# A change to a kernel

A Trainium2 kernel in raw Bass. Each change is traced through the code before it is run; then its result is given, and at the end why.

## The inputs

From the reference program:

~~~python
D_MODEL = 1024
BATCH = 1
SEQ = 256
DEPTH = 2
GRID_W = 64
ROPE_THETA = 10000.0
NORM_EPS = 1e-6
Q_BLOCK = 128
GDN_HEADS = 4
GDN_DK = 128
GDN_DV = 128
GDN_CONV = 5
GDN_CHUNK = 64
DIFF_HEADS = 4
DIFF_DQK = 64
DIFF_DV = 2 * DIFF_DQK
GQA_HEADS = 8
GQA_KV = 2
GQA_DH = 64
N_BRANCH = 3
GDN_W = GDN_HEADS * GDN_DV
DIFF_W = DIFF_HEADS * DIFF_DV
GQA_W = GQA_HEADS * GQA_DH
GDN_QKV = GDN_HEADS * (2 * GDN_DK + GDN_DV)
IN_SIZES = (
    GDN_QKV,
    GDN_W,
    2 * GDN_HEADS,
    2 * GDN_HEADS,
    DIFF_HEADS * 2 * DIFF_DQK,
    DIFF_HEADS * 2 * DIFF_DQK,
    DIFF_W,
    GQA_HEADS * GQA_DH,
    GQA_KV * GQA_DH,
    GQA_KV * GQA_DH,
    N_BRANCH * D_MODEL,
)
IN_COLS = sum(IN_SIZES)
N_GROUPS = 4
EXPERTS_PER_GROUP = 8
N_EXPERTS = N_GROUPS * EXPERTS_PER_GROUP
TOPK = 2
EXPERT_FF = 512
MOE_BLOCK = 256
kernel_name = 'hybrid_gdn_diff_axialgqa_hiermoe_encoder'
~~~

The reference program's inputs, by name, type and shape:

~~~text
x: float32 [1, 256, 1024]
attn_norm_w: float32 [2, 1024]
w_in: float32 [2, 1024, 7440]
gdn_conv_w: float32 [2, 5, 1536]
gdn_a_log: float32 [2, 2, 4]
gdn_dt_bias: float32 [2, 2, 4]
gdn_norm_w: float32 [2, 128]
diff_lambda: float32 [2, 4, 64]
diff_norm_w: float32 [2, 128]
gqa_q_norm_w: float32 [2, 64]
gqa_k_norm_w: float32 [2, 64]
w_branch_a: float32 [2, 512, 1024]
w_branch_b: float32 [2, 512, 1024]
w_branch_c: float32 [2, 512, 1024]
w_out: float32 [2, 1024, 1024]
ffn_norm_w: float32 [2, 1024]
router_group_w: float32 [2, 1024, 4]
router_group_b: float32 [2, 4]
router_expert_w: float32 [2, 1024, 32]
router_expert_b: float32 [2, 32]
expert_w_gate: float32 [2, 32, 1024, 512]
expert_w_up: float32 [2, 32, 1024, 512]
expert_w_down: float32 [2, 32, 512, 1024]
final_norm_w: float32 [1024]
~~~

## The kernel

This version passes the check below. Parts that the changes do not touch are left out, as marked.

~~~python
import concourse.bass as bass
from concourse import mybir
from contextlib import ExitStack
import math
F32 = mybir.dt.float32
F32R = mybir.dt.float32r
BF16 = mybir.dt.bfloat16
I32 = mybir.dt.int32
ALU = mybir.AluOpType
ACT = mybir.ActivationFunctionType
AX = mybir.AxisListType
P = 128
D_MODEL = 1024
SEQ = 256
NT = SEQ // P
KC = D_MODEL // P
# ... lines 17 to 20 left out
N_EXPERTS = 32
# ... lines 22 to 24 left out
CAP = 32
ROUTER = 8 + 32
ROUNDS = SEQ // CAP
SETS = 3
# ... lines 29 to 31 left out
C_Q, C_Z, C_BA, C_DQ, C_DK, C_DV, C_CQ, C_CKV, C_GATE = 0, 1536, 2048, 2064, 2576, 3088, 3600, 4112, 4368
RING = 6
UNITS = 5
U_CQ, U_CKV, U_DQ, U_DK, U_DV, U_GQ, U_GK, U_GV, U_Z = range(9)
ORDER = (2, 1, 0)
U_GATE0, U_BRANCH, U_GATE1 = (9, 12, 15), (11, 13, 16), (10, 14, 17)
U_OUT = 18
N_FIXED = 20
K_IDENT, K_ONES, K_UF, K_UB, K_SF, K_SB = (128 * n for n in range(6))
# ... lines 41 to 52 left out
def shape_constants():
# ... lines 54 to 63 left out
    cols = np.arange(32)
    c[:, K_SAME:K_SAME + HEADS] = part[:, None] == np.arange(HEADS)
    c[:, K_UNIT:K_UNIT + 32] = row[:, None] == cols
    for d in range(2):
        for n in range(LEVELS):
            s = 1 << n
            first = cols[(cols >> n & 1) == d]
            second = (row >> n & 1) != d
            if n == 0:
                pair = (row[:, None] >> 1 == cols >> 1) & ((row & 1) == d)[:, None] & ((cols & 1) != d)
# ... lines 74 to 100 left out
def encoder_trunk(nc, x, attn_norm_w, w_in, gdn_conv_w, gdn_a_log, gdn_dt_bias, gdn_norm_w, diff_lambda, diff_norm_w,
# ... lines 102 to 107 left out
    def sb(name, cols, dt=F32):
        start_of[name] = (nc.sbuf_base + 31) // 32 * 32
        return top.enter_context(nc.sbuf_tensor(name, [P, cols], dt))
    def rounded(name, tensor, at, *dims):
        t = nc.alloc_sbuf_tensor_at(name, [P, math.prod(dims)], F32R, offset=start_of[tensor] + 4 * at)
        return view(t, 0, *dims)
# ... lines 114 to 119 stand in the diff
    par = sb("par", 1320)
    small = sb("small", 768)
    nbi = sb("nbi", N_EXPERTS, I32)
    ps = [top.enter_context(nc.psum_tensor(f"ps{i}", [P, 512], F32)) for i in range(8)]
    def view(t, at, *dims):
# ... lines 125 to 130 left out
    ident = cst[:, K_IDENT:K_IDENT + P]
# ... lines 132 to 140 left out
    X = view(x_sb, 0, NT, D_MODEL)
    HT = view(hT, 0, KC, SEQ)
    XN = view(xn, 0, NT, D_MODEL)
# ... lines 144 to 158 left out
    KV_BA = 256 + 16
    convrows = param(128)
    assert p_at[0] <= 1320
# ... lines 162 to 183 left out
    emask, etop = tiny(NT, N_EXPERTS), tiny(NT, 8)
    e1, esum, w01 = tiny(NT), tiny(NT), tiny(NT, 2)
    assert s_at[0] <= 768, s_at[0]
# ... lines 187 to 190 left out
    assigned_bf = exact[:, 2 * P:2 * P + NT * N_EXPERTS].rearrange("p (t e) -> p t e", t=NT)
    hot = view(arena, 2880, 5, NT, N_EXPERTS)
# ... lines 193 to 196 left out
    nbf = view(arena, 3296, N_EXPERTS)
    over = view(arena, 3328, N_EXPERTS, 8)
    jend, jstart = view(arena, 3584, N_EXPERTS), view(arena, 3616, N_EXPERTS)
    jf = view(arena, 3648, 2)
    jcmp = view(arena, 3652, 2, N_EXPERTS)
# ... lines 202 to 218 left out
    QT, KT = view(arena, 8960, HEADS, SEQ), view(arena, 9984, HEADS, SEQ)
# ... lines 220 to 240 left out
    HT_hi, HT_lo = rounded("hT_high", "ring", SPARE, KC, SEQ), rounded("hT_low", "hT", 0, KC, SEQ)
    w_hi = rounded("w_high", "arena", 8704, 4, 512)
    early_w_hi = rounded("early_w_high", "ring", SPARE + 2048, 4, 512)
    mergedT_hi, mergedT_lo = rounded("merged_high", "hT", 0, KC, SEQ), rounded("merged_low", "arena", 0, KC, SEQ)
    o_w_hi = rounded("o_w_high", "arena", 2048, 3, 512)
    b_w_hi = rounded("b_w_high", "arena", 13056, 4, 512)
    w_lo = [rounded(f"w_low{n}", "ring", n * 4096, 4096) for n in range(UNITS)]
    yT_hi = [rounded(f"yT_high{n}", "arena", 1024 * n, HEADS, SEQ) for n in range(3)]
    yT_lo = [rounded(f"yT_low{n}", "arena", at, HEADS, SEQ) for n, at in enumerate((3072, 11040, 15136))]
    merged = view(arena, 13088, NT, D_MODEL)
# ... lines 251 to 254 left out
    xg = view(arena, 576, KC, CAP)
# ... lines 256 to 258 left out
    junk = view(arena, 0, NT, D_MODEL)
    spread_sb = view(arena, 2048, SEQ)
    fin = view(xn, 0, NT, D_MODEL)
    fw = view(arena, 1792, D_MODEL)
    def slot(u):
        return ring[:, (u % UNITS) * 4096:(u % UNITS + 1) * 4096]
    def expert_slot(n):
        return ring[:, n * 4096:(n + 1) * 4096] if n < RING else view(arena, 3872 + (n - RING) * 4096, 4096)
    def unit8(u):
        return slot(u).rearrange("p (c n) -> p c n", c=8)
# ... lines 269 to 271 left out
    def sem(name):
        if name not in names:
            names[name] = top.enter_context(nc.semaphore(name))
        return names[name]
    def sem_again(name, old):
        names[name] = sem(old)
        return names[name]
    landed = [sem(f"unit_landed{n}") for n in range(UNITS)]
    used_at = {}
    (m_sel, m_gathered, m_rows, m_turned, m_xg, m_tw, m_selwT, m_gu, m_sg, m_hid, m_hid_turned, m_hidT, m_down, m_y,
     m_end, m_scattered, m_chain, m_jobs, m_jobs_turned) = (
# ... lines 283 to 289 stand in the diff
                pool.sem_clear(names[name])
    p_columns, p_early, p_late = sem("column_params_landed"), sem("early_params_landed"), sem("late_params_landed")
    def units_of(n):
        return len(range(n, N_FIXED, UNITS))
    def unit_landed(eng, l, u):
        eng.wait_ge(landed[u % UNITS], 16 * (l * units_of(u % UNITS) + u // UNITS + 1))
    def load_unit(sp, l, u):
        if u >= UNITS:
            sp.wait_ge(*used_at[u - UNITS])
        cols = {U_DQ: C_DQ, U_DK: C_DK, U_DV: C_DV, U_CQ: C_CQ, U_GQ: C_Q, U_GK: C_Q + 512, U_GV: C_Q + 1024, U_Z: C_Z}
        for k, b in enumerate(ORDER):
            cols[U_GATE0[k]] = C_GATE + b * D_MODEL
            cols[U_GATE1[k]] = C_GATE + b * D_MODEL + 512
        if u in U_BRANCH:
            w = (w_branch_a, w_branch_b, w_branch_c)[ORDER[U_BRANCH.index(u)]]
            src = w[l:l + 1].rearrange("o (c p) n -> p (o c) n", p=P)
            dst = slot(u).rearrange("p (c n) -> p c n", c=4)
        elif u == U_CKV:
            src = w_in[l:l + 1, :, C_CKV:C_CKV + 256].rearrange("o (c p) n -> p (o c) n", c=KC)
            dst = unit8(u)[:, :, 0:256]
        elif u >= U_OUT:
            n = u - U_OUT
            src = w_out[l:l + 1, :, n * 512:(n + 1) * 512].rearrange("o (c p) n -> p (o c) n", c=KC)
            dst = unit8(u)
        else:
            src = w_in[l:l + 1, :, cols[u]:cols[u] + 512].rearrange("o (c p) n -> p (o c) n", c=KC)
            dst = unit8(u)
        sp.dma_start(dst, src).then_inc(landed[u % UNITS], 16)
        if u == U_CKV:
            sp.dma_start(unit8(u)[:, :, 256:KV_BA], w_in[l:l + 1, :, C_BA:C_BA + 16].rearrange("o (c p) n -> p (o c) n", c=KC)).then_inc(p_early, 16)
    def last_unit(n):
        return max(u for u in range(N_FIXED) if u % UNITS == n)
    def load_early(sp, l):
        one = slice(l, l + 1)
        for dst, src in (
# ... lines 325 to 327 left out
        ):
            sp.dma_start(dst, src).then_inc(p_columns, 16)
    def load_more(sp, l):
        one = slice(l, l + 1)
        for dst, src in (
            (qn_w, gqa_q_norm_w[one].broadcast_to([P, 64])),
            (kn_w, gqa_k_norm_w[one].broadcast_to([P, 64])),
        ):
            sp.dma_start(dst, src).then_inc(p_early, 16)
    def load_late(sp, l):
        one = slice(l, l + 1)
        for dst, src in (
# ... lines 340 to 346 left out
            (rw[:, :, 8:ROUTER], router_expert_w[one].rearrange("o (c p) n -> p (o c) n", c=KC)),
            (rb[:, 0:N_GROUPS], router_group_b[one].broadcast_to([P, N_GROUPS])),
            (rb[:, 8:ROUTER], router_expert_b[one].broadcast_to([P, N_EXPERTS])),
        ):
            sp.dma_start(dst, src).then_inc(p_late, 16)
# ... lines 352 to 358 stand in the diff
        src = w[bass.ds(l * N_EXPERTS + e, 1)].rearrange("o p c f -> p o c f")
        sp.dma_start(dst, src).then_inc(m_land[n], 16)
    def chain(eng, s):
        count = [0]
        def link(ins):
            count[0] += 1
            ins.then_inc(s, 1)
            eng.wait_ge(s, count[0])
# ... lines 367 to 375 left out
    def roots(pool, asked, given, args):
        for n, a in enumerate(args):
# ... lines 378 to 382 left out
    z_sq, z_asked, z_root, z_w, z_out, z_y = (sem("z_" + n) for n in ("squares", "root_asked", "root", "gain", "stored", "y"))
    s_x, s_ident, s_cst = (top.enter_context(nc.semaphore(n)) for n in ("x_landed", "identity_landed", "constants_landed"))
    m_x = sem("m_x_written")
    a_squares, a_asked, a_root, a_spread, a_turned, a_convt, a_gain, a_ht = (
        sem("a_" + n) for n in ("squares", "root_asked", "root", "root_spread", "turned", "columns_turned", "gain", "hT"))
    a_banks, spread = ps[4:8], ps[3][:, 0:SEQ]
# ... lines 389 to 394 stand in the diff
    def gdn_columns(i, low=False):
        unit = w_lo[(U_GQ + i // HEADS) % UNITS].rearrange("p (c n) -> p c n", c=KC) if low else unit8(U_GQ + i // HEADS)
        return unit[:, :, i % HEADS * DH:(i % HEADS + 1) * DH]
    def gdn_high(act, l, i):
# ... lines 399 to 401 left out
    def gdn_low(pool, i):
        pool.wait_ge(d_hi, i + 1)
        pool.tensor_tensor(gdn_columns(i, low=True), gdn_columns(i), g_hi[i % 4].bitcast(F32), ALU.subtract).then_inc(d_lo, 1)
    streamed_b = (U_CQ, U_CKV, U_DQ, U_DK, U_DV)
    items = [(u, t) for u in streamed_b for t in range(NT)]
    roped = 8
    chunks_b = [(u, j, KV_BA if u == U_CKV else 512) for u in streamed_b for j in range(KC)]
    used_at.update({u: (b_used, KC * (n + 1)) for n, u in enumerate(streamed_b)})
    def product_done(i):
        return b_used, KC * (i // NT + 1)
    def x_ready(eng, l):
        if l == 0:
            eng.wait_ge(s_x, 16)
        else:
            eng.wait_ge(m_x, 4)
    def project_sync(sp, l):
        if l == 0:
            sp.dma_start(cst[:, 0:P], consts[:, 0:P]).then_inc(s_ident, 16)
            sp.dma_start(cst[:, K_HALF:K_ALL], consts[:, K_HALF:K_ALL]).then_inc(s_ident, 16)
            sp.dma_start(X, x.rearrange("b (t p) d -> p (b t) d", p=P)).then_inc(s_x, 16)
# ... lines 422 to 425 left out
            for u in range(1, UNITS):
                load_unit(sp, l, u)
            load_late(sp, l)
        for u in range(UNITS, UNITS + 5):
# ... lines 430 to 432 left out
    def project_tensor(pe, l):
        pe.wait_ge(s_ident, 32)
        x_ready(pe, l)
        for c in range(KC):
            for t in range(NT):
                ins = pe.transpose(a_banks[c // 2][:, (c % 2) * SEQ + t * P:(c % 2) * SEQ + (t + 1) * P],
                                   X[:, t, c * P:(c + 1) * P], ident)
            if c % 2:
                ins.then_inc(a_turned, 1)
            if c == 3:
                pe.wait_ge(p_columns, 16 * 3 * (l + 1))
                pe.transpose(ps[2][:, 0:76], convrows[0:76], ident[0:76, 0:76]).then_inc(a_convt, 1)
        pe.wait_ge(a_root, 1)
        for t in range(NT):
            ins = pe.matmul(spread[:, t * P:(t + 1) * P], bcast(rstd[:, t:t + 1], [P, P]), ident, start=True, stop=True)
        ins.then_inc(a_spread, 1)
        def heads(i):
# ... lines 450 to 452 left out
            for j in range(2 if items[i][0] == U_CKV else HEADS):
                ins = pe.transpose(ps[4 + i % 2][:, j * P:(j + 1) * P], rope_b[:, i % 2, j * P:(j + 1) * P], ident)
            ins.then_inc(b_turned, 1)
        for q, (u, c, cols) in enumerate(chunks_b):
            n = q // KC
            if c == 0 and n >= 2:
# ... lines 459 to 465 stand in the diff
                pe.matmul(bank, HT_hi[:, c, tok], w, start=(c == 0), stop=False)
                pe.matmul(bank, HT_hi[:, c, tok], w_low, start=False, stop=False)
                ins = pe.matmul(bank, HT_lo[:, c, tok], w, start=False, stop=(c == KC - 1))
            ins.then_inc(b_used, 1)
# ... lines 470 to 472 left out
    def project_scalar(act, l):
# ... lines 474 to 479 left out
        def heads_out(i):
            u, t = items[i]
            dst = {U_DQ: dqT, U_DK: dkT, U_CQ: cqT, U_CKV: ckT}[u]
            nh = 2 if u == U_CKV else HEADS
            act.wait_ge(b_turned, i + 1)
            act.activation(dst[:, :, t * P:(t + 1) * P],
# ... lines 486 to 489 left out
        def w_high(q):
            u, c, cols = chunks_b[q]
            if c == 0:
                unit_landed(act, l, u)
                if u == U_CKV:
# ... lines 495 to 497 left out
            act.activation(b_w_hi[:, q % 4, 0:cols], unit8(u)[:, c, 0:cols], ACT.Copy).then_inc(b_hi, 1)
        x_ready(act, l)
        act.activation(junk[:, 0], X[:, 0], ACT.Square, accum_out=ss[:, 0:1]).then_inc(a_squares, 1)
# ... lines 501 to 514 left out
        for q, (u, c, cols) in enumerate(chunks_b):
# ... lines 516 to 532 left out
    def project_vector(v, l):
        link = chain(v, b_chain)
        ask, got = root_asker(v, b_asked, b_root)
        def rope(i):
# ... lines 537 to 554 left out
            else:
# ... lines 556 to 564 left out
                if u == U_CKV:
                    v.tensor_copy(cv[:, t], src[:, 128:256])
                    v.tensor_copy(bar[:, t], src[:, 256:KV_BA])
                link(v.tensor_reduce(hss[:, 0:nh], squares[:, i % 2, 0:nh * 64].rearrange("p (h d) -> p h d", d=64), AX.X, ALU.add))
# ... lines 569 to 597 left out
        def low(j):
            v.wait_ge(b_hh, j + 1)
            v.tensor_tensor(HT_lo[:, 2 * j:2 * j + 2], HT[:, 2 * j:2 * j + 2], HT_hi[:, 2 * j:2 * j + 2].bitcast(F32),
                            ALU.subtract).then_inc(b_hl, 1)
        def w_low(q):
            u, c, cols = chunks_b[q]
            v.wait_ge(b_hi, q + 1)
            v.tensor_tensor(w_lo[u % UNITS][:, c * 512:c * 512 + cols], unit8(u)[:, c, 0:cols], b_w_hi[:, q % 4, 0:cols].bitcast(F32),
                            ALU.subtract).then_inc(b_lo, 1)
        x_ready(v, l)
        v.tensor_tensor_reduce(junk[:, 1], X[:, 1], X[:, 1], 1.0, 0.0, ALU.mult, ALU.add, accum_out=ss[:, 1:2]).then_inc(a_squares, 1)
        v.wait_ge(a_squares, NT)
        v.tensor_scalar(rstd, ss, 1.0 / D_MODEL, EPS, ALU.mult, ALU.add).then_inc(a_asked, 1)
# ... lines 611 to 623 left out
        low(1)
        scaled(2)
        w_low(2)
        scaled(3)
        w_low(3)
# ... lines 629 to 635 stand in the diff
    def project_pool(pool, l):
        pool.wait_ge(s_ident, 32)
        roots(pool, a_asked, a_root, [rstd])
        for j in (2, 3):
            pool.wait_ge(b_hh, j + 1)
            pool.tensor_tensor(HT_lo[:, 2 * j:2 * j + 2], HT[:, 2 * j:2 * j + 2], HT_hi[:, 2 * j:2 * j + 2].bitcast(F32),
                               ALU.subtract).then_inc(b_hlp, 1)
        if l == 0:
            pool.wait_ge(s_cst, 16)
            pool.tensor_copy(strict_bf, strict[0])
            pool.tensor_copy(ones_bf, ones)
# ... lines 647 to 652 stand in the diff
    with nc.Block() as block:
        @block.sync
        def _(sp):
            project_sync(sp, 0)
# ... lines 657 to 668 left out
    for l in range(depth):
        g_ffn = g_ffns[l % 2]
        c_score, c_max, c_exp, c_prob = sem("c_scores"), sem("c_max"), sem("c_exp"), sem("c_probs")
        c_turned, c_pT, c_pv, c_y, c_chain = (sem("c_" + n) for n in ("turned", "probsT", "pv", "y", "chain"))
        d_fill, d_empty, d_conv, d_silu, d_sq, d_norm = (sem("d_" + n) for n in ("fill", "empty", "conv", "silu", "squares", "norm"))
        d_asked, d_root = sem("d_root_asked"), sem("d_root")
# ... lines 675 to 682 stand in the diff
            return fills_at[kind, g, 1] + 1
        f_hi, f_lo, f_used = (sem("f_" + n) for n in ("w_high", "w_low", "w_used"))
        f_sq_b, f_sq, f_yn, f_on, f_zc, f_zs, f_ya, f_t, f_yh, f_yl, f_sig, f_m, f_chain = (
            sem("f_" + n) for n in ("squares_b", "squares", "y_normed", "o_normed", "z_copied", "z_silu", "ya", "turned", "yT_high", "yT_low", "gates",
                                    "merged", "chain"))
        f_asked, f_root = sem("f_root_asked"), sem("f_root")
        streamed = [u for u in range(U_Z, U_OUT)]
        chunks = [(u, j) for u in streamed for j in range(8)]
        ended = {u: 8 * n + 7 for n, u in enumerate(streamed)}
        EARLY = 16
        used_at.update({u: (f_used, q + 1) for u, q in ended.items()})
        def chunk(u, j, low=False):
            at = (j % 4) * 1024 + j // 4 * 512 if u in U_BRANCH else j * 512
            return (w_lo[u % UNITS] if low else slot(u))[:, at:at + 512]
# ... lines 697 to 700 left out
        tok = (qtok, ktok, vtok)
        used_at.update({U_GQ + g: (d_fill, filled("proj", g)) for g in range(3)})
        with nc.Block() as block:
            @block.sync
            def _(sp):
                for u in range(UNITS + 5, UNITS + 8):
                    load_unit(sp, l, u)
            @block.tensor
            def _(pe):
# ... lines 710 to 719 left out
                def turn(s, m, f):
# ... lines 721 to 723 left out
                    for t in range(NT):
                        for kt in range(NT):
                            ins = pe.transpose(ps[4][:, kt * SEQ + t * P:kt * SEQ + (t + 1) * P],
                                               probs[:, s % 2, m, t, kt * P:(kt + 1) * P], ident)
# ... lines 728 to 741 left out
                def fill(kind, g, w):
# ... lines 743 to 746 left out
                    if kind == "proj":
# ... lines 748 to 755 left out
                    elif kind == "tok":
                        pe.wait_ge(d_silu, g + 1)
                        for h in range(HEADS):
                            ins = pe.transpose(bank[:, h * DH:(h + 1) * DH], conv[:, g % 2, h, w * P:(w + 1) * P], ident)
                    else:
                        pe.wait_ge(d_norm, g + 1)
                        for h in range(HEADS):
                            ins = pe.transpose(bank[:, h * P:(h + 1) * P], tok[g][:, w, h], ident)
# ... lines 764 to 767 left out
                for s in range(STEPS):
                    for piece in pieces[s]:
# ... lines 770 to 779 left out
            def _(act):
# ... lines 781 to 800 left out
                def empty(kind, g, w):
# ... lines 802 to 804 left out
                    if kind == "proj":
                        if g == 2 and w == 0:
                            act.wait_ge(d_conv, 2)
                        dst, src = pad[:, g % 2, 2 * w:2 * w + 2, 2:2 + SEQ], bank[:, :].rearrange("p (h t) -> p h t", h=2)
                    elif kind == "tok":
                        dst, src = tok[g][:, w], bank[:, :].rearrange("p (h d) -> p h d", h=HEADS)
                    else:
                        if g == 0 and w == 0:
                            act.wait_ge(d_conv, 6)
                        dst, src = (QT, KT)[g][:, :, w * P:(w + 1) * P], bank[:, :].rearrange("p (h t) -> p h t", h=HEADS)
                    act.activation(dst, src, ACT.Copy).then_inc(d_empty, 1)
# ... lines 816 to 818 left out
                def square(g):
                    act.wait_ge(d_empty, filled("tok", g))
                    act.activation(conv_flat[:, g % 2], tok[g].rearrange("p t h d -> p (t h d)"),
# ... lines 822 to 825 left out
                for s in range(STEPS):
                    for piece in pieces[s]:
                        empty(*piece)
                        if piece[0] == "proj":
# ... lines 830 to 832 left out
                        if piece in (("tok", 0, 1), ("tok", 1, 1)):
# ... lines 834 to 847 left out
            def _(v):
# ... lines 849 to 854 left out
                v.tensor_reduce(lsum, lprod, AX.X, ALU.add)
# ... lines 856 to 858 left out
                def maxima(s):
                    v.wait_ge(c_score, s + 1)
                    for m in range(2):
                        ins = v.tensor_reduce(mx[:, s % 2, 2 * m:2 * m + 2],
                                              ps[2 * (s % 2) + m][:, :].rearrange("p (t k) -> p t k", t=NT), AX.X, ALU.max)
# ... lines 864 to 870 left out
                link(v.tensor_tensor(nlam, lexp[:, 1:2], lexp[:, 0:1], ALU.subtract))
                link(v.tensor_tensor(nlam, nlam, cst[:, K_LAM + 2 * l:K_LAM + 2 * l + 1], ALU.subtract))
# ... lines 873 to 878 left out
                def convolve(g, w):
                    v.wait_ge(d_empty, fills_at["proj", g, w] + 1)
                    if g == 2:
                        v.wait_ge(d_fill, filled("tok", 0))
# ... lines 883 to 893 left out
                def l2norm(g):
                    v.wait_ge(d_sq, g + 1)
                    link(v.tensor_reduce(qss, conv_flat[:, g % 2].rearrange("p (t h d) -> p t h d", t=NT, h=HEADS), AX.X, ALU.add))
# ... lines 897 to 900 left out
                    v.tensor_tensor(tok[g], tok[g], bcast(qrs.unsqueeze(3), [P, NT, HEADS, DH]), ALU.mult).then_inc(d_norm, 1)
                def weigh(s):
# ... lines 903 to 911 left out
                    for t in range(NT):
                        ins = v.tensor_scalar(probs[:, b, 1, t], probs[:, b, 1, t], rl[:, b, t:t + 1], None, ALU.mult)
                    link(ins)
                    for t in range(NT):
# ... lines 916 to 923 stand in the diff
                    if s + 1 < STEPS:
                        weigh(s + 1)
                    if s + 2 < STEPS:
                        maxima(s + 2)
                    for f, *args in work.get(s, []):
# ... lines 929 to 941 left out
            def _(pool):
                for i in (2, 3):
                    gdn_low(pool, i)
                cleared(pool, "h_", "f_", "m_", "expert_landed")
# ... lines 946 to 948 left out
        e_gc, e_gcc, e_gr, e_kk, e_d, e_e, e_m = (sem("e_" + n) for n in ("gc", "gc_copied", "gc_rows", "kk", "diff", "exp", "masked"))
        e_lt, e_y, e_ym, e_z, e_xa, e_chain = (sem("e_" + n) for n in ("lt", "y", "ym", "z", "updated", "chain"))
        e_u, e_v, e_kd, e_s, e_sc, e_ks, e_r, e_o, e_small, e_int = (
            sem("e_" + n) for n in ("u", "v", "kd", "s", "s_copied", "ks", "r", "o", "small", "qk_masked"))
        e_t, e_xt, e_lta, e_lta_dve, e_xb, e_xb_dve, e_di, e_di_act, e_di_pool = (
            sem("e_" + n) for n in ("inverse_turned", "dt", "jobs", "lt_packed_vector", "x_spread", "x_spread_vector", "blocks_vector", "blocks_act", "blocks_pool"))
        e_y6, e_ym6, e_ym6_act, e_t6, e_dt, e_dt_act, e_z6 = (
            sem("e_" + n) for n in ("y_last", "ym_last", "ym_last_act", "last_turned", "dt_vector", "dt_act", "z_last"))
        e_zero, e_lto = sem("e_zeroed"), sem("e_lt_off_blocks")
# ... lines 958 to 965 left out
        def per_head(cols):
            return bcast(cols.unsqueeze(2), [P, HEADS, P])
# ... lines 968 to 977 left out
        with nc.Block() as block:
            @block.tensor
            def _(pe):
# ... lines 981 to 1000 left out
                def dense(q):
# ... lines 1002 to 1008 left out
                    for t in range(NT):
                        tok = slice(t * P, (t + 1) * P)
                        pe.matmul(dense_at[t][:, :], HT_hi[:, c, tok], high_of(q), start=(c == 0), stop=False)
                        pe.matmul(dense_at[t][:, :], HT_hi[:, c, tok], chunk(u, j, low=True), start=False, stop=False)
                        ins = pe.matmul(dense_at[t][:, :], HT_lo[:, c, tok], high_of(q), start=False, stop=(c == KC - 1))
# ... lines 1014 to 1016 left out
                def turned(n, d):
# ... lines 1018 to 1020 left out
                    for G in (2 * d, 2 * d + 1):
                        for h in range(HEADS):
                            ins = pe.matmul(t_at[d][quarter(h), (G % 2) * P:(G % 2 + 1) * P], XA[:, 4 * G + h], ident, start=True, stop=True)
# ... lines 1024 to 1204 left out
            def _(pool):
                def early_low(q):
                    u, j = chunks[q]
                    pool.wait_ge(f_hi, q + 1)
                    pool.tensor_tensor(chunk(u, j, low=True), chunk(u, j), high_of(q).bitcast(F32), ALU.subtract).then_inc(f_lo, 1)
# ... lines 1210 to 1237 left out
            def _(v):
# ... lines 1239 to 1242 left out
                v.tensor_tensor(kdec, gtot, gc, ALU.subtract).then_inc(e_gcc, 1)
# ... lines 1244 to 1278 left out
                for n in range(1, LEVELS + 1):
# ... lines 1280 to 1296 left out
                    if n < LEVELS:
                        for d in range(2):
# ... lines 1299 to 1301 left out
                            v.tensor_tensor(x, x, z_at[d][:, 0:P].rearrange("p (m b s) -> p m b s", m=8, s=1 << n), ALU.subtract).then_inc(e_xa, 1)
# ... lines 1303 to 1328 left out
                for d in range(2):
# ... lines 1330 to 1333 left out
                    v.tensor_tensor(R2[:, d], vtok[:, t], R2[:, d], ALU.subtract).then_inc(e_r, 1)
# ... lines 1335 to 1344 left out
        with nc.Block() as block:
# ... lines 1346 to 1354 left out
            def _(pe):
# ... lines 1356 to 1361 left out
                def product(u):
                    for j in range(8):
# ... lines 1364 to 1374 left out
                        for t in range(NT):
                            tok = slice(t * P, (t + 1) * P)
# ... lines 1377 to 1403 left out
            def _(act):
# ... lines 1405 to 1411 left out
                def gates(k, n):
                    act.wait_ge(f_used, ended[(U_GATE0, U_GATE1)[n][k]] + 1)
# ... lines 1414 to 1423 left out
                follows = {first + 1: [(high, 2)], first + 3: [(squares,)], first + 5: [(silu_z,)], first + 7: [(gates, 0, 0)],
                           ended[U_BRANCH[0]] + 3: [(high, 1)], ended[U_GATE0[1]] + 3: [(high, 0)]}
                for k in range(3):
                    for n in range(2):
                        if (k, n) != (0, 0):
                            follows.setdefault(ended[(U_GATE0, U_GATE1)[n][k]] + 3, []).append((gates, k, n))
                for q, (u, j) in enumerate(chunks):
# ... lines 1431 to 1441 left out
            def _(v):
                link = chain(v, f_chain)
                ask, got = root_asker(v, f_asked, f_root)
                def low(y):
                    n = ORDER.index(y)
                    v.wait_ge(f_yh, n + 1)
                    for j in range(2):
                        part = slice(2 * j, 2 * j + 2)
                        ins = v.scalar_tensor_tensor(yT_lo[y][:, part].rearrange("p h t -> p (h t)"), yT_banks[y][j][:, :], gains[y],
                                                     yT_hi[y][:, part].rearrange("p h t -> p (h t)"), ALU.mult, ALU.subtract)
                    ins.then_inc(f_yl, 1)
                def root_b():
                    v.wait_ge(f_sq_b, 1)
                    link(v.tensor_reduce(yss[:, 0:8], ysq.rearrange("p (g e) -> p g e", e=DH), AX.X, ALU.add))
# ... lines 1456 to 1461 left out
                def root_a():
                    v.wait_ge(f_sq, 1)
                    link(v.tensor_reduce(yss[:, 8:16], ysq_a.rearrange("p (g e) -> p g e", e=DH), AX.X, ALU.add))
# ... lines 1465 to 1474 left out
                def merge(k, n):
                    v.wait_ge(f_used, ended[U_BRANCH[k]] + 1 - (4 if n == 0 else 0))
                    for t in range(NT):
                        i = 4 * k + 2 * n + t
                        v.wait_ge(f_sig, i + 1)
                        dst = merged[:, t, n * 512:(n + 1) * 512]
                        if k == 0:
                            v.tensor_tensor(dst, ps[2 * n + t][:, :], sig[:, i % 4], ALU.mult).then_inc(f_m, 1)
                        else:
                            link(v.tensor_tensor(sig[:, i % 4], ps[2 * n + t][:, :], sig[:, i % 4], ALU.mult))
                            v.tensor_tensor(dst, dst, sig[:, i % 4], ALU.add).then_inc(f_m, 1)
                first = EARLY
                follows = {first + 2: [(low, 2)], first + 4: [(root_b,)], first + 6: [(norm_b,)], first + 8: [(root_a,)], first + 10: [(norm_a,)],
                           first + 12: [(gated_a,)], ended[U_BRANCH[0]] + 4: [(low, 1)], ended[U_GATE0[1]] + 4: [(low, 0)]}
                for k in range(3):
                    follows.setdefault(ended[U_BRANCH[k]] - 1, []).append((merge, k, 0))
                    follows.setdefault(ended[U_GATE1[k] if k else U_BRANCH[k]] + 2, []).append((merge, k, 1))
                for q, (u, j) in enumerate(chunks):
# ... lines 1493 to 1495 left out
                    v.tensor_tensor(chunk(u, j, low=True), chunk(u, j), high_of(q).bitcast(F32), ALU.subtract).then_inc(f_lo, 1)
# ... lines 1497 to 1504 left out
        h_t, h_mh, h_ml, h_hi, h_lo, h_used, h_x, h_sq, h_xt, h_xt_act, h_xt_dve, h_xn, h_chain = (
            sem_again("h_" + n, "e_" + old) for n, old in (
                ("turned", "gc"), ("merged_high", "gc_copied"), ("merged_low", "gc_rows"), ("w_high", "kk"), ("w_low", "diff"), ("w_used", "exp"),
                ("residual", "masked"), ("squares", "lt"), ("x_turned", "y"), ("xT_act", "ym"), ("xT_dve", "z"), ("xn", "updated"), ("chain", "chain")))
        h_asked, h_root, h_gain = (sem_again("h_" + n, "e_" + old) for n, old in (("root_asked", "u"), ("root", "v"), ("router_gain", "kd")))
        used_at.update({U_OUT + n: (h_used, KC * (n + 1)) for n in range(2)})
        chunks = [(U_OUT + n, c) for n in range(2) for c in range(KC)]
        h_r, h_rt, h_rs, h_gm, h_ge, h_e1, h_ev, h_a, h_pos, h_nb = (
            sem_again("h_" + n, "e_" + old) for n, old in (
                ("router", "s"), ("router_copied", "s_copied"), ("router_turned", "ks"), ("group_max", "r"), ("group_exp", "o"), ("pair", "small"),
                ("pair_exp", "qk_masked"), ("assigned", "inverse_turned"), ("pos", "dt"), ("jobs_counted", "jobs")))
        def x_half(n):
# ... lines 1517 to 1526 stand in the diff
                n = eng.value_load(nbi[0:1, bass.ds(i * SETS + k, 1)], min_val=1, max_val=ROUNDS)
# ... lines 1528 to 1534 stand in the diff
                of_expert(N_EXPERTS // SETS, k)
            eng.free_register(J)
        with nc.Block() as block:
            @block.sync
            def _(sp):
                for n in range(RING, RING + 3):
                    if n == RING + 2:
                        sp.wait_ge(h_t, 4)
                    load_expert(sp, l, n // 3, n)
# ... lines 1544 to 1559 stand in the diff
                    load(i, 3 * k + 2)
                def next_expert(i, n):
                    load_expert(sp, l, (i + 1) * SETS + n // 3, n)
                def next_unit(i, n):
                    if n < UNITS:
                        load_unit(sp, l + 1, n)
                if l + 1 < depth:
                    load_early(sp, l + 1)
                    load_more(sp, l + 1)
# ... lines 1569 to 1575 stand in the diff
                    refill(N_EXPERTS // SETS - 1, k, next_expert)
                if l + 1 < depth:
                    count(N_EXPERTS // SETS - 1, 2)
                    for k in range(N_EXPERTS % SETS):
                        refill(N_EXPERTS // SETS, k, next_unit)
                sp.free_register(ended)
# ... lines 1582 to 1589 left out
            def _(pe):
                def turn_x(n):
                    for t in range(NT):
                        pe.wait_ge(h_x, 2 * n + t + 1)
                        for c in range(4):
                            ins = pe.transpose(ps[2 * n + c // 2][:, (c % 2) * SEQ + t * P:(c % 2) * SEQ + (t + 1) * P],
                                               X[:, t, n * 512 + c * P:n * 512 + (c + 1) * P], ident)
# ... lines 1597 to 1605 left out
                for c in range(KC):
                    for t in range(NT):
                        ins = pe.transpose(ps[c // 2][:, (c % 2) * SEQ + t * P:(c % 2) * SEQ + (t + 1) * P],
                                           merged[:, t, c * P:(c + 1) * P], ident)
                    if c % 2:
                        ins.then_inc(h_t, 1)
                for q, (u, c) in enumerate(chunks):
                    pe.wait_ge(h_ml, c // 2 + 1)
                    pe.wait_ge(h_lo, q + 1)
                    w, w_low = o_w_hi[:, q % 3], w_lo[u % UNITS][:, c * 512:(c + 1) * 512]
                    for t in range(NT):
                        bank, tok = ps[4 + 2 * (u - U_OUT) + t][:, :], slice(t * P, (t + 1) * P)
                        pe.matmul(bank, mergedT_hi[:, c, tok], w, start=(c == 0), stop=False)
                        pe.matmul(bank, mergedT_hi[:, c, tok], w_low, start=False, stop=False)
                        ins = pe.matmul(bank, mergedT_lo[:, c, tok], w, start=False, stop=(c == KC - 1))
# ... lines 1621 to 1625 left out
                        router(0)
                turn_x(1)
                router(1).then_inc(h_r, 1)
                pe.wait_ge(h_rt, 1)
                for t in range(NT):
# ... lines 1631 to 1637 stand in the diff
                pe.matmul(ps[5][:, 0:32], strict_bf, assigned_bf[:, 0], start=True, stop=True)
                pe.matmul(ps[5][:, 32:64], strict_bf, assigned_bf[:, 1], start=True, stop=False)
# ... lines 1640 to 1646 stand in the diff
                        for g in range(4):
                            ins = pe.matmul(bank_a[32 * g:32 * g + 32, 0:256], sel[:, t], XN[:, t, g * 256:(g + 1) * 256],
                                            start=(t == 0), stop=(t == NT - 1))
                    ins.then_inc(m_gathered, 1)
                def turn(J):
                    pe.wait_ge(m_rows, J)
                    for h in range(2):
                        ins = pe.transpose(bank_a[:, 256 + h * P:256 + (h + 1) * P], rows[:, h * P:(h + 1) * P], ident)
# ... lines 1655 to 1658 left out
                            part = slice(32 * q, 32 * q + 32)
                            ins = pe.matmul(ps[q][:, t * 256:(t + 1) * 256], selwT[part, t], ymoe[part],
                                            start=False, stop=True, skip_group_check=True)
                    return ins
                def job(J, i, k, r):
# ... lines 1664 to 1674 stand in the diff
                    pe.wait_ge(m_selwT, J)
                    pe.wait_ge(m_y, J)
                    scatter()
                    pe.wait_ge(m_hid, J)
                    for c in range(4):
                        for g in range(4):
                            part = slice(32 * g, 32 * g + 32)
                            ins = pe.matmul(bank_c[part, c * CAP:(c + 1) * CAP], hid[:, c * 32:(c + 1) * 32], ident[:, part], start=True, stop=True)
                    ins.then_inc(m_hid_turned, 1)
                    turn(pe.snap(J + 1))
                    pe.wait_ge(m_hidT, J)
                    pe.wait_ge(m_land[3 * k + 2], landing)
# ... lines 1687 to 1691 left out
                    for t in range(NT):
                        ins = pe.transpose(bank_c[:, 256 + t * P:256 + (t + 1) * P], selw[:, t].rearrange("p g s -> p (g s)"), ident)
                    ins.then_inc(m_tw, 1)
                pe.wait_ge(h_xn, NT)
                gather(1)
                turn(1)
                pe.wait_ge(m_jobs, 1)
# ... lines 1699 to 1705 stand in the diff
                    project_tensor(pe, l + 1)
            @block.scalar
            def _(act):
                def xT_out(n):
                    act.wait_ge(h_xt, 2 * n + 2)
                    act.activation(XT[:, 4 * n + 2:4 * n + 4].rearrange("p c t -> p (c t)"), ps[2 * n + 1][:, :], ACT.Copy).then_inc(h_xt_act, 1)
                for q, (u, c) in enumerate(chunks):
# ... lines 1713 to 1719 left out
                    act.activation(o_w_hi[:, q % 3], unit8(u)[:, c], ACT.Copy).then_inc(h_hi, 1)
# ... lines 1721 to 1723 left out
                act.activation(junk[:, 0], X[:, 0], ACT.Square, accum_out=ss[:, 0:1]).then_inc(h_sq, 1)
# ... lines 1725 to 1729 left out
                for t in range(NT):
                    act.activation(XN[:, t].rearrange("p (c f) -> p c f", c=KC), X[:, t].rearrange("p (f c) -> p c f", c=KC), ACT.Copy,
                                   scale=rstd[:, t:t + 1]).then_inc(h_xn, 1)
# ... lines 1733 to 1738 left out
                def job(J, i, k, r):
                    act.wait_ge(m_gu, J)
                    act.activation(sg, bank_b[:, 0:P], ACT.Silu).then_inc(m_sg, 1)
# ... lines 1742 to 1746 left out
                jobs(act, job)
                act.wait_ge(m_scattered, 1)
                for q in (0, 2):
                    act.activation(X[:, :, q * 256:(q + 1) * 256], ps[q][:, :].rearrange("p (t n) -> p t n", t=NT), ACT.Copy).then_inc(m_x, 1)
                if l + 1 < depth:
                    project_scalar(act, l + 1)
                else:
                    act.wait_ge(m_x, 4)
                    act.activation(fin[:, 0], X[:, 0], ACT.Square, accum_out=ss[:, 0:1]).then_inc(z_sq, 1)
            @block.vector
            def _(v):
# ... lines 1758 to 1761 left out
                def residual(n):
                    v.wait_ge(h_used, KC * (n + 1))
                    for t in range(NT):
                        dst = X[:, t, n * 512:(n + 1) * 512]
                        v.tensor_tensor(dst, dst, ps[4 + 2 * n + t][:, :], ALU.add).then_inc(h_x, 1)
                for q, (u, c) in enumerate(chunks):
                    if q < 4:
                        v.wait_ge(h_mh, q + 1)
                        v.tensor_tensor(mergedT_lo[:, 2 * q:2 * q + 2].rearrange("p c t -> p (c t)"), ps[q][:, :],
                                        mergedT_hi[:, 2 * q:2 * q + 2].rearrange("p c t -> p (c t)").bitcast(F32), ALU.subtract).then_inc(h_ml, 1)
                    v.wait_ge(h_hi, q + 1)
                    v.tensor_tensor(w_lo[u % UNITS][:, c * 512:(c + 1) * 512], unit8(u)[:, c], o_w_hi[:, q % 3].bitcast(F32),
                                    ALU.subtract).then_inc(h_lo, 1)
                    if q == KC + 1:
                        residual(0)
                    if q == KC + 5:
                        xT_out(0)
                residual(1)
                xT_out(1)
                v.wait_ge(h_x, 4)
                v.tensor_tensor_reduce(junk[:, 1], X[:, 1], X[:, 1], 1.0, 0.0, ALU.mult, ALU.add, accum_out=ss[:, 1:2]).then_inc(h_sq, 1)
                v.wait_ge(h_sq, NT)
                v.tensor_scalar(rstd, ss, 1.0 / D_MODEL, EPS, ALU.mult, ALU.add).then_inc(h_asked, 1)
# ... lines 1785 to 1804 left out
                v.tensor_tensor(e1, etop[:, :, 1], etop[:, :, 0], ALU.subtract).then_inc(h_e1, 1)
# ... lines 1806 to 1860 left out
                def job(J, i, k, r):
# ... lines 1862 to 1875 left out
                    v.wait_ge(m_y, v.snap(J + 1))
# ... lines 1877 to 1879 left out
                for q in (1, 3):
                    v.tensor_copy(X[:, :, q * 256:(q + 1) * 256], ps[q][:, :].rearrange("p (t n) -> p t n", t=NT)).then_inc(m_x, 1)
                if l + 1 < depth:
                    project_vector(v, l + 1)
                else:
                    v.wait_ge(m_x, 4)
                    v.tensor_tensor_reduce(fin[:, 1], X[:, 1], X[:, 1], 1.0, 0.0, ALU.mult, ALU.add, accum_out=ss[:, 1:2]).then_inc(z_sq, 1)
                    v.wait_ge(z_sq, NT)
                    v.tensor_scalar(rstd, ss, 1.0 / D_MODEL, EPS, ALU.mult, ALU.add).then_inc(z_asked, 1)
                    v.wait_ge(z_root, 1)
                    v.wait_ge(z_w, 16)
                    for t in range(NT):
                        v.scalar_tensor_tensor(fin[:, t], X[:, t], rstd[:, t:t + 1], fw, ALU.mult, ALU.mult).then_inc(z_y, 1)
            @block.gpsimd
            def _(pool):
                pool.tensor_tensor(rw, rw, bcast(g_router.unsqueeze(2), [P, KC, 64]), ALU.mult).then_inc(h_gain, 1)
                pool.tensor_tensor(pair_sum, ident[:, 0:ROUTER], ident[:, 64:64 + ROUTER], ALU.add).then_inc(h_gain, 1)
# ... lines 1897 to 1930 left out
~~~

## The check

Each version is built for the chip and then run in the instruction-level simulator with its race detector on. The run must end, and the outputs must be finite and agree with the reference within bounds. A version can fail by a data race, a semaphore race, a deadlock, NaN or inf, wrong values, a read of memory that it has not written, or a refusal by the build. The simulator fills memory that was never written with NaN and refuses most reads of bytes that still belong to an earlier tile.

## Change 1, to the kernel above

~~~diff
--- before.py
+++ after.py
@@ -114,6 +114,8 @@
     ring = sb("ring", RING * 4096)
     x_sb = sb("x_sb", NT * D_MODEL)
     hT = sb("hT", KC * SEQ)
+    assert start_of["hT"] == start_of["x_sb"] + 4 * NT * D_MODEL
+    tenth = nc.alloc_sbuf_tensor_at("tenth_slot", [P, 4096], F32, offset=start_of["x_sb"])
     xn = sb("xn", NT * D_MODEL)
     cst = sb("cst", K_ALL)
     arena = sb("arena", 16160)
@@ -283,7 +285,7 @@
         sem("m_" + n) for n in ("selected", "gathered", "rows_copied", "rows_turned", "xg", "selw_turned", "selwT", "gate_up", "silu",
                                 "hidden", "hidden_turned", "hiddenT", "down", "y", "end", "scattered", "chain", "jobs", "jobs_turned"))
     m_gate = sem("m_gate_done")
-    m_land = [sem(f"expert_landed{n}") for n in range(3 * SETS)]
+    m_land = [sem(f"expert_landed{n}") for n in range(3 * SETS + 1)]
     def cleared(pool, *stages):
         for name in names:
             if name.startswith(stages):
@@ -352,7 +354,7 @@
     def load_expert(sp, l, e, n):
         if n % 3 < 2:
             w = (expert_w_gate, expert_w_up)[n % 3].rearrange("l e (p c) f -> (l e) p c f", c=KC)
-            dst = expert_slot(n).rearrange("p (o c f) -> p o c f", o=1, c=KC)
+            dst = (tenth[:, :] if n == 3 * SETS else expert_slot(n)).rearrange("p (o c f) -> p o c f", o=1, c=KC)
         else:
             w = expert_w_down.rearrange("l e (p c) d -> (l e) p c d", c=4)
             dst = expert_slot(n).rearrange("p (o c d) -> p o c d", o=1, c=4)
@@ -389,6 +391,7 @@
     b_hh, b_hl, b_hlp, b_hi, b_lo, b_used = (sem("b_" + n) for n in ("hT_high", "hT_low", "hT_low_pool", "w_high", "w_low", "w_used"))
     b_free, b_rope, b_turned, b_out = sem("b_free"), sem("b_rope"), sem("b_turned"), sem("b_out")
     b_chain, b_sq, b_asked, b_root = sem("b_chain"), sem("b_squares"), sem("b_root_asked"), sem("b_root")
+    b_kv_lo = sem("b_kv_w_low")
     d_hi, d_lo = sem("d_w_high"), sem("d_w_low")
     g_hi = [rounded(f"g_w_high{n}", tensor, at, KC, DH) for n, (tensor, at) in enumerate(
         (("ring", SPARE + 2048), ("ring", SPARE + 3072), ("arena", 4864), ("xn", 1024)))]
@@ -459,7 +462,10 @@
                 pe.wait_ge(b_free, 2 * n - 2)
             if q < KC:
                 pe.wait_ge(*((b_hl, c // 2 + 1) if c < 4 else (b_hlp, c // 2 - 1)))
-            pe.wait_ge(b_lo, q + 1)
+            if u == U_CKV:
+                pe.wait_ge(b_kv_lo, c + 1)
+            else:
+                pe.wait_ge(b_lo, q + 1 if n == 0 else q + 1 - KC)
             w, w_low = b_w_hi[:, q % 4, 0:cols], w_lo[u % UNITS][:, c * 512:c * 512 + cols]
             for t in range(NT):
                 bank, tok = ps[(2 * n + t) % 4][:, 0:cols], slice(t * P, (t + 1) * P)
@@ -629,7 +635,7 @@
         v.wait_ge(s_cst, 16)
         for q, (u, c, cols) in enumerate(chunks_b):
             n = q // KC
-            if q >= 4:
+            if q >= 4 and u != U_CKV:
                 w_low(q)
             if n >= 1 and c in (3, 6):
                 rope(2 * (n - 1) + c // 6)
@@ -647,6 +653,11 @@
             pool.memset(rw[:, :, N_GROUPS:8], 0.0)
             pool.memset(rw[:, :, ROUTER:], 0.0)
             pool.memset(rb[:, N_GROUPS:8], -3e38)
+        for q, (u, c, cols) in enumerate(chunks_b):
+            if u == U_CKV:
+                pool.wait_ge(b_hi, q + 1)
+                pool.tensor_tensor(w_lo[u % UNITS][:, c * 512:c * 512 + cols], unit8(u)[:, c, 0:cols], b_w_hi[:, q % 4, 0:cols].bitcast(F32),
+                                   ALU.subtract).then_inc(b_kv_lo, 1)
         roots(pool, b_asked, b_root, [hrs[:, 0:8], hrs[:, 0:8], hrs[:, 0:2], hrs[:, 0:2]])
         for i in range(2):
             gdn_low(pool, i)
@@ -675,8 +686,8 @@
         g_dve, g_act = sem("g_dve"), sem("g_act")
         STEPS = 8
         first_fill = [s if s < 4 else 4 + 2 * (s - 4) for s in range(STEPS + 1)]
-        pieces = [[("proj", 0, 0), ("proj", 0, 1)], [("proj", 1, 0), ("proj", 1, 1)], [("proj", 2, 0), ("tok", 0, 0), ("tok", 0, 1)],
-                  [("tok", 1, 0), ("tok", 1, 1)], [("proj", 2, 1)], [], [("back", 0, 0), ("back", 0, 1)],
+        pieces = [[("proj", 0, 0), ("proj", 0, 1)], [("proj", 1, 0), ("proj", 1, 1)], [("proj", 2, 0)],
+                  [("tok", 0, 0), ("tok", 0, 1), ("proj", 2, 1)], [("tok", 1, 0), ("tok", 1, 1)], [], [("back", 0, 0), ("back", 0, 1)],
                   [("tok", 2, 0), ("tok", 2, 1), ("back", 1, 0), ("back", 1, 1)]]
         fills_at = {k: n for n, k in enumerate(k for step in pieces for k in step)}
         def filled(kind, g):
@@ -916,8 +927,8 @@
                         ins = v.scalar_tensor_tensor(probs[:, b, 0, t], probs[:, b, 0, t], rinv[:, b, t:t + 1], probs[:, b, 1, t],
                                                      ALU.mult, ALU.add)
                     ins.then_inc(c_prob, 1)
-                work = {0: [(convolve, 0, 0), (convolve, 0, 1)], 1: [(convolve, 1, 0), (convolve, 1, 1)], 2: [(l2norm, 0)],
-                        3: [(convolve, 2, 0)], 4: [(convolve, 2, 1)], 5: [(l2norm, 1)]}
+                work = {0: [(convolve, 0, 0), (convolve, 0, 1)], 1: [(convolve, 1, 0), (convolve, 1, 1)],
+                        3: [(l2norm, 0), (convolve, 2, 0)], 4: [(convolve, 2, 1)], 5: [(l2norm, 1)]}
                 weigh(0)
                 for s in range(STEPS):
                     b = s % 2
@@ -1517,10 +1528,11 @@
             return X[:, :, n * 512:(n + 1) * 512]
         bank_a, bank_b, bank_c, bank_d = ps[4:8]
         wd = [expert_slot(3 * k + 2).rearrange("p (c n) -> p c n", c=4) for k in range(SETS)]
+        h_kept = sem_again("h_residual_kept", "e_x_spread")
         def gate_up(k):
             pair = ring[:, 3 * k * 4096:(3 * k + 2) * 4096] if k < 2 else view(arena, 3872, 8192)
             return pair.rearrange("p (u c g f) -> p u c g f", u=2, c=KC, g=4)
-        def jobs(eng, body):
+        def jobs(eng, body, apart=0):
             J = eng.alloc_register(f"jobs{l}")
             eng.reg_mov(J, 1)
             def of_expert(i, k):
@@ -1528,7 +1540,10 @@
                 with eng.Fori(0, n) as r:
                     body(eng.snap(J), i, k, r)
                     eng.reg_add(J, J, 1)
-            with eng.Fori(0, N_EXPERTS // SETS) as i:
+            for i in range(apart):
+                for k in range(SETS):
+                    of_expert(i, k)
+            with eng.Fori(apart, N_EXPERTS // SETS) as i:
                 for k in range(SETS):
                     of_expert(i, k)
             for k in range(N_EXPERTS % SETS):
@@ -1544,16 +1559,20 @@
                 for n in range(3, 5):
                     sp.wait_ge(*used_at[last_unit(n)])
                     load_expert(sp, l, 1, n)
+                sp.wait_ge(h_xn, NT)
+                sp.wait_ge(h_kept, 1)
+                load_expert(sp, l, SETS, 3 * SETS)
                 sp.wait_ge(h_nb, 1)
                 ended = sp.alloc_register(f"jobs_ended{l}")
                 sp.reg_mov(ended, 0)
                 def count(i, k):
                     n = sp.value_load(nbi[0:1, bass.ds(i * SETS + k, 1)], min_val=1, max_val=ROUNDS)
                     sp.reg_add(ended, ended, n)
-                def refill(i, k, load):
+                def refill(i, k, load, gate=True):
                     count(i, k)
-                    sp.wait_ge(m_gate, sp.snap(ended))
-                    load(i, 3 * k)
+                    if gate:
+                        sp.wait_ge(m_gate, sp.snap(ended))
+                        load(i, 3 * k)
                     sp.wait_ge(m_gu, sp.snap(ended))
                     load(i, 3 * k + 1)
                     sp.wait_ge(m_down, sp.snap(ended))
@@ -1569,7 +1588,13 @@
                     load_late(sp, l + 1)
                 else:
                     sp.dma_start(fw, final_norm_w.rearrange("(o d) -> o d", o=1).broadcast_to([P, D_MODEL])).then_inc(z_w, 16)
-                with sp.Fori(0, N_EXPERTS // SETS - 1) as i:
+                def next_but_one(i, n):
+                    load_expert(sp, l, (i + 2) * SETS if n == 0 else (i + 1) * SETS + n // 3, n)
+                for k in range(SETS):
+                    refill(0, k, next_but_one)
+                for k in range(SETS):
+                    refill(1, k, next_expert, gate=k > 0)
+                with sp.Fori(2, N_EXPERTS // SETS - 1) as i:
                     for k in range(SETS):
                         refill(i, k, next_expert)
                 for k in range(N_EXPERTS % SETS):
@@ -1631,7 +1656,7 @@
                     ins = pe.matmul(ps[5][:, 128 + t * ROUTER:128 + (t + 1) * ROUTER], routed[:, t * P:(t + 1) * P], pair_sum, start=True, stop=True)
                 ins.then_inc(h_rs, 1)
                 def residual(q):
-                    pe.matmul(ps[q][:, :].rearrange("p (t n) -> p t n", t=NT), ident, X[:, :, q * 256:(q + 1) * 256], start=True, stop=True)
+                    return pe.matmul(ps[q][:, :].rearrange("p (t n) -> p t n", t=NT), ident, X[:, :, q * 256:(q + 1) * 256], start=True, stop=True)
                 for q in range(3):
                     residual(q)
                 pe.wait_ge(h_a, 1)
@@ -1640,7 +1665,7 @@
                 pe.matmul(ps[5][:, 32:64], ones_bf, assigned_bf[:, 0], start=False, stop=True)
                 pe.matmul(ps[5][:, 64:96], ones_bf, assigned_bf[:, 0], start=True, stop=False)
                 pe.matmul(ps[5][:, 64:96], ones_bf, assigned_bf[:, 1], start=False, stop=True).then_inc(h_pos, 1)
-                residual(3)
+                residual(3).then_inc(h_kept, 1)
                 def gather(J):
                     pe.wait_ge(m_sel, J)
                     for t in range(NT):
@@ -1664,11 +1689,18 @@
                     pe.wait_ge(m_xg, J)
                     landing = i * 16 + 16 if isinstance(i, int) else pe.snap(i * 16 + 16)
                     w = gate_up(k)
+                    spare = tenth[:, :].rearrange("p (c g f) -> p c g f", c=KC, g=4)
                     for u in range(2):
-                        pe.wait_ge(m_land[3 * k + u], landing)
+                        from_tenth = k == 0 and u == 0 and isinstance(i, int) and i == 1
+                        if from_tenth:
+                            pe.wait_ge(m_land[3 * SETS], 16)
+                        elif k == 0 and u == 0:
+                            pe.wait_ge(m_land[0], max(i * 16, 16) if isinstance(i, int) else pe.snap(i * 16))
+                        else:
+                            pe.wait_ge(m_land[3 * k + u], landing)
                         for c in range(KC):
                             for g in range(4):
-                                ins = pe.matmul(bank_b[32 * g:32 * g + 32, u * P:(u + 1) * P], xg[:, c], w[:, u, c, g],
+                                ins = pe.matmul(bank_b[32 * g:32 * g + 32, u * P:(u + 1) * P], xg[:, c], spare[:, c, g] if from_tenth else w[:, u, c, g],
                                                 start=(c == 0), stop=(c == KC - 1))
                         ins.then_inc((m_gate, m_gu)[u], 1)
                     gather(pe.snap(J + 1))
@@ -1699,7 +1731,7 @@
                 for n in range(2):
                     ins = pe.transpose(bank_c[0:1, 256 + n * P:256 + (n + 1) * P], jf[:, n:n + 1], ident)
                 ins.then_inc(m_jobs_turned, 1)
-                jobs(pe, job)
+                jobs(pe, job, apart=2)
                 pe.wait_ge(m_end, 1)
                 scatter().then_inc(m_scattered, 1)
                 if l + 1 < depth:
~~~

### Trace

1. The diff, in order.
   - `tenth` is a new F32 [P, 4096] alias at the start of `x_sb`.
   - `m_land` grows from 9 to 10 semaphores.
   - `load_expert` with n = 9 writes `tenth`.
   - `b_kv_lo` is a new semaphore, and PE waits on it for `U_CKV`. Its `b_lo` targets change for the units after `U_CKV`.
   - DVE skips `w_low` for `U_CKV`, and Pool does that work before `roots`.
   - `pieces` and `work` move tok0, tok1, proj(2,1) and l2norm(0).
   - `h_kept` reuses `e_x_spread`.
   - `jobs` gains `apart`.
   - SP loads the tenth slot, and the refills of i = 0 and 1 are peeled.
   - `residual` returns its matmul, and residual(3) increments `h_kept`.
   - `job` picks `tenth` at i = 1, k = 0, u = 0. PE passes apart=2.

2. Extent of `tenth`: 4096 × 4 = 16384 bytes. `x_sb` holds 2 × 1024 × 4 = 8192 bytes, and `hT` holds 8 × 256 × 4 = 8192. The assert fixes them adjacent, so the alias ends where `hT` ends and does not reach `xn`. The view splits into c = 8, g = 4, f = 128, which is the shape of `w[:, u, c, g]`. The output stays `bank_b[32g:32g+32, 0:128]`.

3. Does the DMA into `tenth` overrun live X or hT? SP issues it after `sp.wait_ge(h_xn, NT)` and `sp.wait_ge(h_kept, 1)`.
   - Readers of X in this block ahead of the load are DVE's in-place `residual`, `turn_x`, both square reductions, the two XN activations and PE's residuals 0 to 3. Value 2 of `h_xn` means that both activations completed, and those follow the squares through `rstd`.
   - `residual(3).then_inc(h_kept, 1)` is the last PE read of X. The Trainium skill's tensor-engine page states that matmuls complete in program order, so this also covers residuals 0 to 2, the transposes and the products from `mergedT_hi`.
   - DVE's read of `mergedT_hi` precedes `h_ml`, which PE waited for.
   The printed readers are closed. Views in the omitted definitions cannot be checked.

4. Does X return while `tenth` is live? X is written after `act.wait_ge(m_scattered, 1)`. PE reaches that scatter after the jobs of i = 1, which waited on `m_land[9]` ≥ 16 and read the slot. Since `min_val=1` declares that every expert has a job, that wait always runs. Ordered.

5. Can SP stall for ever on the new waits? `h_kept` needs PE to pass `h_a`, and `h_xn` needs the root path. Neither needs a load that SP issues later. The job loads for experts 0 and 1 are separate. No printed cycle results.

6. Which expert is in each gate slot?
   - Expert 0 is in slot 0, and expert 3 is in `tenth` through `load_expert(sp, l, SETS, 9)`; 9 % 3 = 0 selects the gate weight.
   - `refill(0, 0, next_but_one)` has n = 0 and loads expert (0+2)·3 = 6 into slot 0. For n = 1, 2 it loads expert 3; for n = 3..5, expert 4; for n = 6..8, expert 5.
   - `refill(1, 0, gate=False)` leaves slot 0 alone and loads expert 6's up and down weights. k = 1, 2 load experts 7 and 8.
   - i = 2, k = 0 loads expert 9; i = 8 loads 27; the remainder loads 30 and 31.
   Each job finds its own expert.

7. Values of `m_land[0]`: the loads are experts 0, 6, 9, ..., 30.
   - i = 0 waits max(0, 16) = 16.
   - i = 2 waits 32, i = 5 waits 80.
   - The remainder i = 10 waits 160, and there are ten loads.
   The load of 6 follows the last `m_gate` of expert 0, so its increments cannot fill an earlier wait. Slot 1 still lands once per i and keeps `i * 16 + 16`. `m_gate` is incremented for the tenth-slot jobs too, so `ended` remains the right cumulative target at refill(1, 1).

8. Peeling on PE: i = 0 and 1 are Python integers, then Fori runs 2..9, then i = 10. J advances in all of them, so it matches the other engines' Fori(0, 10). The nbi index 3i + k accepts integers, as the remainder already shows.

9. Stale semaphore values: `expert_landed9` begins with a prefix in `cleared(pool, "h_", "f_", "m_", "expert_landed")`. `h_residual_kept` is covered by "h_" in a later layer. No other printed `sem_again` takes `x_spread`. The clear of "e_" and "b_" is in omitted lines; both clear by prefix over `names`. About 150 semaphores are visible, two more than before, under the 256 in hardware; the builder's share is not visible.

10. CKV lows: q = 8..15. PE waits `b_kv_lo` 1..8 there. For CQ, `b_lo` is 1..8; DVE then skips to q = 16, which makes `b_lo` 9, and PE waits 16 + 1 − 8 = 9. At q = 39 both are 32. Pool reads `b_w_hi` slot q % 4 after `b_hi` ≥ q + 1 and writes `w_lo` in SBUF with operands like those of `gdn_low`. The reload of the ring slot waits on `b_used`, which follows PE's wait on the low half. ACT's reuse wait for `b_w_hi` is omitted.

11. Can Pool's new place deadlock with `roots`? DVE's `rope(0)` comes at q = 11 and needs a root, which Pool now serves after low 15. Low 15 needs `b_hi` 16, hence ACT's high 15, whose slot is last used by q = 11. PE's q = 11 needs only Pool's fourth low. That chain does not include DVE's `rope(0)`. An ACT `heads_out(0)` before high 15, or a PE `heads(0)` before q = 11, could close a cycle. Those placements are in omitted lines, and the printed lines show no cycle.

12. `pieces`: the new fill indices are proj0 0,1; proj1 2,3; proj(2,0) 4; tok0 5,6; proj(2,1) 7; tok1 8,9; back0 10,11; the rest to 15. PE and ACT both follow this list, and `fills_at` gives every target. `used_at` for U_GV becomes 8 instead of 10, consistently.

13. Does the conv buffer get overwritten too soon? square(0) writes `conv_flat[:, 0]`, and l2norm(0) reads it after `d_sq` ≥ 1. On DVE, step 3 puts l2norm(0) ahead of convolve(2, 0), which writes the same buffer and also waits `d_fill` ≥ 7. convolve(2, 1) in step 4 waits `d_empty` ≥ 8, delivered in ACT's step 3. tok1 in step 4 precedes l2norm(1) in step 5. back(0) needs `d_norm` 1 and `d_conv` 6, both reached by step 4. `first_fill` is numerically unrelated to fill positions (ends at 12, fills end at 16). The order closes.

14. Weighing: the riskiest access is the DMA into `tenth` over X and hT, closed by `sp.wait_ge(h_xn, NT)` with `sp.wait_ge(h_kept, 1)`. Residual doubt is the unseen ACT and PE placements in projection, and hidden users of hT. No fault follows from the printed lines, so the forecast is that it passes.

Verdict before the run: it passes the check (chance of passing: 77 in 100).

### Result

The version passed the check. It also gave the right result on a Trainium2 chip.

## Why change 1 passed

A near version failed with a data race:

~~~text
RaceCondition: Single-core race (core 0)
WRITE(arena) without proper synchronization with prior op WRITE(arena) which is Activation instruction #109, but this WRITE is only synchronized with Activation instructions through #107.
Prior Instruction I-1492 : ACT Activation wait:S[d_empty]>=7 out=[dt.float32@arena_set+11040:[[16160, 128], [1, 1024]]] in=[dt.float32@arena_set+13088:[[16160, 128], [1, 1024]], 0, 1, 0] func=ActivationFunctionType.Square  update:S[d_squares]++1
[cut]
~~~

From that version to this one:

~~~diff
--- before.py
+++ after.py
@@ -929,5 +929,5 @@
                     ins.then_inc(c_prob, 1)
                 work = {0: [(convolve, 0, 0), (convolve, 0, 1)], 1: [(convolve, 1, 0), (convolve, 1, 1)],
-                        3: [(convolve, 2, 0)], 4: [(convolve, 2, 1), (l2norm, 0)], 5: [(l2norm, 1)]}
+                        3: [(l2norm, 0), (convolve, 2, 0)], 4: [(convolve, 2, 1)], 5: [(l2norm, 1)]}
                 weigh(0)
                 for s in range(STEPS):
~~~

The most easily broken place is the buffer `conv[:, 0]`. The change moves tok0 to step 3, so ACT's `square(0)`, which waits `d_empty` at `filled("tok", 0)` = 7, writes `conv_flat[:, 0]` in the same step in which DVE runs `convolve(2, 0)` into that buffer.

The printed waits of `convolve(2, 0)` are `d_empty` ≥ 5 and `v.wait_ge(d_fill, filled("tok", 0))`, which is 7. They cover the projection's evacuation and PE's transposes out of `conv`, but not the square that follows them on ACT.

What orders it is `3: [(l2norm, 0), (convolve, 2, 0)]`: `l2norm(0)` begins with `v.wait_ge(d_sq, g + 1)`, so DVE has seen the square finish, and its reduce has read the squares, before the convolution starts. Its `link` makes DVE wait for that reduce.

The near version differs only in placing `l2norm(0)` in step 4. Its message names an ACT `Square` with `wait:S[d_empty]>=7` writing arena+11040, and a WRITE synchronized only through Activation #107 while the square is #109. The later writer is not named; it is likely `convolve(2, 0)`. The deciding rule, that a second writer on another engine must wait on the first writer's completion, comes from the message and the code.

The trace in hindsight. Step 13 decided it: it asked whether the conv buffer is overwritten too soon and closed it with `l2norm(0)` standing before `convolve(2, 0)` behind `d_sq` ≥ 1, exactly what the near version lacks. Step 14 ranked the DMA into `tenth` higher; the passing run includes that DMA, but no printed run takes its waits away.

Recounted: fills 0 to 15, U_GV's target 8 against 10 before, `m_land[0]` ending at 160 after ten loads, `b_lo` 9 at q = 16 and 32 at q = 39.

Steps 3, 9, 10 and 11 left open hidden users of hT, the clear of "e_" before `h_kept`, ACT's reuse wait and the placement of the heads; step 13's `d_conv` 6 also rests on left-out lines. The passing check shows no fault there in the run made.

To carry over. When a pipeline schedule moves a producer next to another engine's reuse of the same scratch buffer, check that the reusing engine has already waited on the last write to that buffer, not merely on the transposes that read it before.
